# A change to a kernel

A Trainium2 kernel in raw Bass. Each change is traced through the code before it is run; then its result is given, and at the end why.

## The inputs

From the reference program:

~~~python
D_MODEL = 1024
BATCH = 1
SEQ = 512
DEPTH = 1
GRID_W = 64
MEM_LEN = 256
N_BRANCHES = 3
RET_HEADS = 4
RET_QK_DIM = 128
RET_V_DIM = 256
RET_CHUNK = 128
ROPE_BASE = 10000.0
NA_HEADS = 8
NA_HEAD_DIM = 64
NA_ROWS = 8
NA_COLS = 16
XA_HEADS = 4
XA_HEAD_DIM = 128
MOE_GROUPS = 4
MOE_EXPERTS_PER_GROUP = 4
MOE_TOP_K = 2
MOE_D_FF = 512
RMS_EPS = 1e-6
GN_EPS = 1e-5
RET_QK_WIDTH = RET_HEADS * RET_QK_DIM
RET_V_WIDTH = RET_HEADS * RET_V_DIM
NA_WIDTH = NA_HEADS * NA_HEAD_DIM
XA_WIDTH = XA_HEADS * XA_HEAD_DIM
IN_SPLITS = (RET_QK_WIDTH, RET_QK_WIDTH, RET_V_WIDTH, RET_V_WIDTH, NA_WIDTH, NA_WIDTH, NA_WIDTH, XA_WIDTH, N_BRANCHES * D_MODEL)
IN_WIDTH = 2 * RET_QK_WIDTH + 2 * RET_V_WIDTH + 3 * NA_WIDTH + XA_WIDTH + N_BRANCHES * D_MODEL
DEPTH_2 = 2
CTX_LEN = 256
ROPE_THETA = 10000.0
EPS = 1e-6
Q_BLOCK = 128
MLA_HEADS = 4
MLA_Q_RANK = 256
MLA_KV_RANK = 128
MLA_NOPE = 64
MLA_ROPE = 32
MLA_V = 64
DIFF_HEADS = 4
DIFF_QK = 32
DIFF_V = 2 * DIFF_QK
GQA_HEADS = 8
def setup_inputs(seed=0):
    out = dict(first_inputs(seed))
    for name, value in second_inputs(seed + 1).items():
        if name != "x":
            out[name + "_2"] = value
    return out
def setup_inputs(seed=0):
    import zlib
    import numpy as np
    out = dict(_drawn_inputs(seed))
    spreads = {}
    factors = {'ret_norm_gain': 14.223,
     'na_rpb': 12.648,
     'g_mem': 8.0,
     'b_router_group': 26.715,
     'b_router_expert': 22.706,
     'g_final': 2.79,
     'g_attn_pre_2': 3.048,
     'g_mla_q_2': 8.0,
     'g_mla_kv_2': 6.485,
     'lambda_q2_2': 4.429,
     'lambda_k2_2': 7.562,
     'g_diff_sub_2': 24.024,
     'g_gqa_q_2': 8.0,
     'g_gqa_k_2': 8.0,
     'g_ffn_post_2': 2.897,
     'g_ffn': 5.349,
     'g_attn_post_2': 4.95,
     'lambda_q1_2': 8.0,
     'lambda_k1_2': 8.0}
    for name, (base, spread) in spreads.items():
        noise = np.random.default_rng([zlib.crc32(name.encode()), seed]).standard_normal(out[name].shape)
        drawn = base * np.exp(spread * noise) if base else spread * noise
        out[name] = jnp.asarray(drawn.astype(out[name].dtype))
    for name, factor in factors.items():
        out[name] = (out[name] * factor).astype(out[name].dtype)
    return out
~~~

## The kernel

This version passes the check below. Parts that the changes do not touch are left out, as marked.

~~~python
import math
from contextlib import ExitStack, contextmanager
import numpy as np
import concourse.bass as bass
from concourse import mybir
P = 128
D = 1024
KT = D // P
SEQ = 512
CTX = 256
ALL = SEQ + CTX
F32 = mybir.dt.float32
# ... lines 13 to 17 left out
CHUNK = BLOCKS * P
RING = 3
# ... lines 20 to 23 left out
HT = HIDDEN // P
PART = 4
FFN_LOOPS, LAST_PART = HT // PART, HT % PART
HALF = 8
SPLITS = 3
FFN_HALVES = 3 * HT
LAYERS = 2
MLA_H, DIFF_H, GQA_H = 4, 4, 8
# ... lines 32 to 38 left out
MOE_FIRST = 96
GROUPS, IN_GROUP = 4, EXPERTS // 4
EXPERT_CHUNKS = 3 * D * D_FF // (P * CHUNK)
UNIT_CHUNKS = IN_GROUP * EXPERT_CHUNKS
UNITS = SEQ // P + GROUPS - 1
FFN_FIRST = [MOE_FIRST + UNITS * UNIT_CHUNKS + l * (12 + FFN_HALVES // 2) + 12 for l in range(LAYERS)]
SLOTS = (UNITS + 1) * P
def param_layout():
    at, out = 0, {}
# ... lines 48 to 58 left out
    at, out = 0, {}
# ... lines 60 to 65 left out
class Signal:
    def __init__(self, nc, ctx, name, known):
        self.name, self.sem = name, ctx.enter_context(nc.semaphore(name))
        self.n, self.points, self.new, self.known = 0, {}, [], known.get(name)
    def on(self, *key, also=None):
        self.n += 1
        for k in (key, also):
            if k is not None:
                assert k not in self.points, k
                self.points[k] = (self.n, 0, 1)
                self.new.append(k)
        return self.sem, 1
    def at(self, *key, i=None):
        if self.known is None:
            return self.sem, 1
        first, step, trips = self.known[key]
        if i is None:
            return self.sem, first + step * (trips - 1)
        return self.sem, i * step + first
# ... lines 85 to 98 left out
        self.block = 0
def program(nc, ins, out, known):
# ... lines 101 to 104 left out
    with ExitStack() as ctx:
        def sb(name, *shape):
            return ctx.enter_context(nc.sbuf_tensor(name, [P, *shape], F32))
        def sem(name):
            return ctx.enter_context(nc.semaphore(name))
        ring = sb("ring", RING, CHUNK)
# ... lines 111 to 126 left out
        h_round = nc.alloc_sbuf_tensor_at("h_round", [P, KT, ALL], F32R, offset=h_at)
# ... lines 128 to 170 left out
        slot_row = area(22528, SLOTS)
        mla_q, mla_k = area(0, 4, ALL), area(3072, 4, ALL)
        diff_q, diff_k = area(6144, 2, ALL), area(7680, 2, ALL)
        gqa_q, gqa_k = area(9216, 4, ALL), area(12288, ALL)
# ... lines 175 to 178 left out
        q_low, kv_low, k_pe = area(16896, 2, ALL), area(18432, ALL), area(19200, ALL)
        w_small = area(19968, 2 * 384 + 512)
        trig = area(23040, 4, SEQ)
# ... lines 182 to 189 left out
        h_rest, h_low = pair(0, KT, ALL)
        _, hid_high = pair(6144, PART, ALL)
        hid_rest, hid_low = pair(6144 + PART * ALL, PART, ALL)
        _, w_high = pair(12288, SPLITS, HALF * P)
        _, w_low = pair(12288 + SPLITS * HALF * P, SPLITS, HALF * P)
        ffn_y = area(18432, KT, ALL)
        R, at = {"rank": cc("rank").rearrange("p (t n) -> p t n", t=4)}, 64
# ... lines 197 to 210 left out
        loaded = [sem(f"chunk_loaded{r}") for r in range(RING)]
        inputs_loaded = sem("inputs_loaded")
        context_loaded = sem("context_loaded")
        slots_loaded = sem("slots_loaded")
        late_loaded = sem("late_loaded")
        stored = sem("stored")
        streamed, summed, scored = signal("pe", "streamed"), signal("pe", "summed"), signal("pe", "scored")
        turned, attended, multiplied = signal("pe", "turned"), signal("pe", "attended"), signal("pe", "multiplied")
        squared, rooted, exped = signal("act", "squared"), signal("act", "rooted"), signal("act", "exped")
# ... lines 220 to 225 stand in the diff
        ends = {}
        known_ends = known.get("ends")
        seen = {}
        def stage(name, e, wait=True):
            before = seen.setdefault(name, [0, {}])
            n = before[0]
            before[0] += 1
            ends[(name, n)] = [s.n for s in signals[name]]
            if known_ends is None or not wait:
                return
            for other in ("pe", "act", "dve"):
                for s, value in zip(signals[other], known_ends[(other, n)]):
                    if value > before[1].get(s.name, 0):
                        e.wait_ge(s.sem, value)
                        before[1][s.name] = value
        block = ctx.enter_context(nc.Block())
        @block.sync
        def _(sp):
            for dst, src in ((x[:, :, 0:SEQ], ins["xT"]), (x[:, :, SEQ:ALL], ins["memT"]), (par[:], ins["par"]),
                             (con[:], ins["con"]), (trig128, ins["trig128"]), (dist, ins["dist"]),
                             (rpb, ins["rpb"]), (w_router[:], ins["w_router"])):
                sp.dma_start(dst, src).then_inc(inputs_loaded, 16)
            def load(n, source, i=None):
                sp.dma_start(ring[:, n % RING], source).then_inc(loaded[n % RING], 16)
            for n in range(MOE_FIRST):
                if n >= RING:
                    sp.wait_ge(*streamed.at("chunk", n - RING))
                load(n, stream[n])
            def unit_chunk(group, j):
                return stream[group * UNIT_CHUNKS + (MOE_FIRST + j)]
            sp.wait_ge(*small.at("unit groups"))
            group = sp.value_load(unit_group[0:1, 0:1], min_val=0, max_val=GROUPS - 1)
            for j in range(UNIT_CHUNKS):
                n = MOE_FIRST + j
                sp.wait_ge(*(streamed.at("chunk", n - RING, i=0) if j >= RING else streamed.at("chunk", n - RING)))
                load(n, unit_chunk(group, j))
            with sp.Fori(1, UNITS) as i:
                group = sp.value_load(unit_group[0:1, bass.ds(i, 1)], min_val=0, max_val=GROUPS - 1)
                for j in range(UNIT_CHUNKS):
                    n = MOE_FIRST + j
                    if j >= RING:
                        sp.wait_ge(*streamed.at("chunk", n - RING, i=i))
                    else:
                        sp.wait_ge(*streamed.at("chunk", n + UNIT_CHUNKS - RING, i=i - 1))
                    load(n, unit_chunk(group, j))
            after = MOE_FIRST + UNITS * UNIT_CHUNKS
            for n in range(after, n_chunks + (UNITS - GROUPS) * UNIT_CHUNKS):
                last = n - RING
                layer = [l for l in range(LAYERS) if FFN_FIRST[l] <= last < FFN_FIRST[l] + FFN_HALVES // 2]
                if layer:
                    sp.wait_ge(low_split, FFN_HALVES * layer[0] + 2 * (last - FFN_FIRST[layer[0]]) + 2)
                elif last < after:
                    sp.wait_ge(*streamed.at("chunk", last - (UNITS - 1) * UNIT_CHUNKS))
                else:
                    sp.wait_ge(*streamed.at("chunk", last))
                load(n, stream[n - (UNITS - GROUPS) * UNIT_CHUNKS])
# ... lines 282 to 313 stand in the diff
            return [dict(src=[src(k, c0, cn) for k in range(nk)], ones=mean_of, inv=1.0 / n, write=write,
                         piece=(c0, cn), parts=parts) for c0, cn in pieces]
        def slots(jobs):
            at, user, out_ = 0, {}, []
            for j, job in enumerate(jobs):
# ... lines 319 to 326 left out
        def norm_pe(pe, tag, jobs, square_at=None):
# ... lines 328 to 340 left out
        def norm_act(act, tag, jobs, ready=None):
            for j in range(len(jobs) + 1):
# ... lines 343 to 352 left out
                if j >= 1:
# ... lines 354 to 358 left out
                    nc.scalar.activation(std[0:parts, (j - 1) % 2, 0:cn], ps[0:parts, (j - 1) % 2, 0:cn], ACT.Sqrt,
                                         bias=cols[0:parts, job.get("eps", 0):job.get("eps", 0) + 1],
                                         scale=job["inv"]).then_inc(*rooted.on(tag, j - 1))
        def norm_dve(dve, tag, jobs):
            for j, job in enumerate(jobs):
                cn, parts = job["piece"][1], job["parts"]
                dve.wait_ge(*rooted.at(tag, j))
                if j >= 2:
                    dve.wait_ge(*normed.at(tag, j - 2, "end"))
                r = rstd[0:parts, j % 2, 0:cn]
# ... lines 369 to 389 stand in the diff
                c0, cn = piece
                job = job_of[tag][j]
                for k in range(KT):
                    nc.vector.scalar_tensor_tensor(out=job["src"][k], in0=job["src"][k], scalar=gain(k, c0), in1=r,
                                                   op0=ALU.mult, op1=ALU.mult).then_inc(*normed.on(tag, j, k))
                for k in range(KT):
                    dve.wait_ge(*normed.at(tag, j, k))
                    nc.vector.tensor_tensor(x[:, k, c0:c0 + cn], x[:, k, c0:c0 + cn], job["src"][k], ALU.add)\
                        .then_inc(*normed.on(tag, j, "end" if k == KT - 1 else f"added{k}"))
# ... lines 399 to 402 left out
        def hs(k, c0, cn):
            return h[:, k, c0:c0 + cn]
        job_of["norm_x"] = norm_jobs(xs, KT, SEQ_ONLY, ones, D, write_scaled(hs, lambda k, c0: pc("g_mix", k)))
        job_of["norm_x"] += norm_jobs(xs, KT, [(SEQ, CTX)], ones, D,
                                      write_scaled(hs, lambda k, c0: pc("g_mem", k), final="norm_mem done"))
        job_of["norm_moe"] = norm_jobs(xs, KT, SEQ_ONLY, ones, D, write_scaled(hs, lambda k, c0: pc("g_ffn", k)))
        job_of["norm_first"] = norm_jobs(xs, KT, SEQ_ONLY, ones, D, write_scaled(xs, lambda k, c0: pc("g_final", k)))
        job_of["ret_norm"] = [dict(src=[ret_y[:, 2 * hd + e, :] for e in range(2)], ones=ones, inv=1.0 / 256, eps=1,
                                   piece=(0, SEQ), parts=P,
                                   write=write_scaled(lambda k, c0, cn, hd=hd: ret_y[:, 2 * hd + k, :],
                                                      lambda k, c0, hd=hd: pc("ret_gain", 2 * hd + k)))
                              for hd in range(RET_HEADS)]
        def scal(kind, k, c0):
            a = 8 + (kind * 2 + (1 if c0 >= SEQ else 0)) * 8 + k
            return cols[:, a:a + 1]
        def mod(l, which, k, c0):
            return mods[:, l * 48 + which * 8 + k, (1 if c0 >= SEQ else 0):(2 if c0 >= SEQ else 1)]
# ... lines 420 to 430 stand in the diff
                return q_low[:, k, c0:c0 + cn]
            def kv(k, c0, cn):
                return kv_low[:, c0:c0 + cn]
            jobs = norm_jobs(kv, 1, BOTH, ones, 128, write_scaled(kv, lambda k, c0, l=l: pc(f"mla_kv{l}")))
            jobs += norm_jobs(low, 2, own, ones, 256, write_scaled(low, lambda k, c0, l=l: pc(f"mla_q{l}", k)))
            for t in range(4):
                def gq(k, c0, cn, t=t):
                    return gqa_q[:, t, c0:c0 + cn]
                jobs += norm_jobs(gq, 1, own, ones64, 64, write_scaled(gq, lambda k, c0, l=l: pc(f"gqa_q{l}")))
            def gk(k, c0, cn):
                return gqa_k[:, c0:c0 + cn]
            jobs += norm_jobs(gk, 1, BOTH, ones64, 64, write_scaled(gk, lambda k, c0, l=l: pc(f"gqa_k{l}")))
            job_of["low", l] = jobs
            jobs = []
# ... lines 445 to 453 left out
        def take(pe, i=None, first=0, count=1):
            b = chunks.block
            n, o = b // BLOCKS, b % BLOCKS
            if o == 0:
                if i is None:
                    pe.wait_ge(loaded[n % RING], 16 * (n // RING + 1))
                else:
                    pe.wait_ge(loaded[n % RING], i * (16 * UNIT_CHUNKS // RING) + 16 * (n // RING + 1))
# ... lines 462 to 465 left out
        def group(pe, key, banks, rhs, K, pieces, out_cols=None, i=None):
            for k in range(K):
                w = take(pe, i)
                for pi, (c0, cn) in enumerate(pieces):
# ... lines 470 to 472 left out
                    if k == K - 1:
                        mm.then_inc(*streamed.on(*key, pi, also=also))
                    elif also:
                        mm.then_inc(*streamed.on(*also))
        def after_norm(pe, tag, shifted=False):
# ... lines 478 to 484 stand in the diff
            for pi, (c0, cn) in enumerate(pieces):
                for t, key in enumerate(keys):
                    for k in range(KT):
                        if t == 0:
                            ready(k, pi)
# ... lines 490 to 492 left out
                    mm.then_inc(*streamed.on(*key, pi, also=chunk_end() if last else None))
# ... lines 494 to 516 left out
        def project_move(engine, which, tag, ms, pieces_of, dst):
            for g, m, pi, c0, cn in tiles(ms, pieces_of):
                if g % 2 != which:
                    continue
                engine.wait_ge(*streamed.at(tag, m, pi))
                d, s = dst(m, c0, cn, ps[:, g % 8, 0:cn])
                if which == 0:
                    nc.scalar.activation(d, s, ACT.Copy).then_inc(*act_moved.on(tag, g))
                else:
                    nc.vector.tensor_copy(d, s).then_inc(*dve_moved.on(tag, g))
        def values_pe(pe, tag, token_tiles, lhs, nb, g0=0):
            start = chunks.block
            taken = [take(pe, count=nb) for _ in range(KT)]
            for t in range(token_tiles):
                if g0 + t >= 8:
                    pe.wait_ge(*moved_at(tag, g0 + t - 8))
                for k in range(KT):
# ... lines 534 to 536 left out
                    if t == token_tiles - 1 and k < KT - 1 and used % BLOCKS == 0:
                        mm.then_inc(*streamed.on("chunk", used // BLOCKS - 1))
                mm.then_inc(*streamed.on(tag, g0 + t, also=chunk_end() if t == token_tiles - 1 else None))
        def values_move(engine, which, tag, token_tiles, dst, width, g0=0):
            for t in range(token_tiles):
                if (g0 + t) % 2 != which:
                    continue
                engine.wait_ge(*streamed.at(tag, g0 + t))
                s = ps[:, (g0 + t) % 8, 0:width]
                if which == 0:
                    nc.scalar.activation(dst(t), s, ACT.Copy).then_inc(*act_moved.on(tag, g0 + t))
# ... lines 548 to 716 left out
        WIN_AT = [min(max(16 * t - 8, 0), GRID_W - WIN) for t in range(4)]
# ... lines 718 to 722 left out
        def na_bias(u):
            hd, t = u // 4, u % 4
            shift = WIN_AT[t] - 16 * t + 15 + 1
# ... lines 726 to 753 left out
        KINDS = [("mla", hd, 96 ** -0.5) for hd in range(MLA_H)] + [("gqa", hd, 64 ** -0.5) for hd in range(GQA_H)] + \
                [("diff", hd, 32 ** -0.5) for hd in range(2 * DIFF_H)]
        def block2_attention(l, on_context):
# ... lines 757 to 759 left out
            def score(u, k0, kn):
                kind, hd, _ = KINDS[u // per_head]
                q, k, _, _ = head_parts(kind, hd)
# ... lines 763 to 770 left out
            def dest(n):
                _, _, _, (buf, tile, half) = head_parts(*KINDS[n][:2])
                a = half * 64
                return buf[a:a + 64, tile, q0:q0 + width], ps[a:a + 64, 6 + n % 2, 0:width]
            return Attention(("heads", l, on_context), len(KINDS), per_head, keys, lambda u: KINDS[u // per_head][2],
                             score, mix, dest, prob, prob_t)
        attentions = {l: [block2_attention(l, c) for c in ([False, True] if l < LAYERS - 1 else [False])]
                      for l in range(LAYERS)}
        rope1 = [(ret_q[:, t, :], 0, P, "rot128", trig128[:, 0, :], trig128[:, 1, :]) for t in range(4)]
        rope1 += [(ret_k[:, t, :], 0, P, "rot128", trig128[:, 0, :], trig128[:, 1, :]) for t in range(4)]
# ... lines 781 to 797 stand in the diff
                dve.wait_ge(*multiplied.at(tag, j))
# ... lines 799 to 806 stand in the diff
            return lambda m, c0, cn, s: (flat[m][:, c0:c0 + cn], s)
        def na_store(m, c0, cn, s):
            d = (na_q, na_k, na_v)[m // 4][:, m % 4, :]
            return d.rearrange("p (w r) -> p r w", r=GRID_H), s.rearrange("p (r w) -> p r w", w=GRID_W)
        def in2_store(m, c0, cn, s):
            flat = [q_low[:, 0], q_low[:, 1], diff_q[:, 0], diff_q[:, 1]] + [gqa_q[:, t] for t in range(4)] + \
                   [kv_low, k_pe, diff_k[:, 0], diff_k[:, 1], gqa_k]
# ... lines 814 to 816 left out
        def in2_pieces(l):
            return lambda m: SEQ_ONLY if m < 8 and l == LAYERS - 1 else BOTH
# ... lines 819 to 827 left out
            plain["out2", l] = (KT, KT, hs, own, to_tiles(attn_y))
        def run_plain(e, which, tag, ready=None):
            ms, K, rhs, pieces_of, dst = plain[tag]
# ... lines 831 to 844 left out
        def run_values(e, which, tag):
            n, lhs, nb, dst = value_stages[tag]
# ... lines 847 to 852 left out
        def lifts(l):
            own = BOTH if l < LAYERS - 1 else SEQ_ONLY
            jobs = []
# ... lines 856 to 865 left out
        def lift_pe(pe, l):
            jobs = lifts(l)
# ... lines 868 to 873 left out
        def lift_move(e, which, l):
            jobs = lifts(l)
# ... lines 876 to 899 left out
        def ffn_part_pe(pe, l, part, n, i, own):
# ... lines 901 to 907 left out
            for t in range(n):
                for b, what in enumerate(("gate", "up")):
# ... lines 910 to 919 left out
                    for pi, mm in enumerate(ends_):
                        last = pi == len(ends_) - 1
                        mm.then_inc(*streamed.on("ffn", l, part, what, t, pi, also=("half", l, part, q) if last else None))
            for m in range(KT):
                if m >= 4:
                    wait_down(m - 4, part, i)
                for k in range(n):
# ... lines 927 to 930 left out
                    if m == 0:
                        for pi in range(len(own)):
                            pe.wait_ge(*when(fused, i, "ffn", l, part, "low", k, pi))
                    ends_ = split_products(pe, [2 * (m % 4) + pi for pi in range(len(own))], q, block_ % HALF,
                                           hid_high[:, k, :], hid_low[:, k, :], own, k == 0, k == n - 1)
                for pi, mm in enumerate(ends_):
                    last = pi == len(ends_) - 1 and block_ % HALF == HALF - 1
                    mm.then_inc(*streamed.on("ffn", l, part, "down", m, pi, also=("half", l, part, q) if last else None))
        def high_part(act, l, q, i, free):
            c = FFN_FIRST[l] + q // 2
            value = 16 * (c // RING + 1)
            act.wait_ge(loaded[c % RING], i * (16 * 3 * PART // 2 // RING) + value if i is not None else value)
# ... lines 943 to 945 left out
            nc.scalar.activation(w_high[:, q % SPLITS, :], ring[:, c % RING, a:a + HALF * P], ACT.Copy)\
                .then_inc(high_split, 1)
        def ffn_part_act(act, l, part, n, i, own):
            first = 0 if part == "loop" else 12 * FFN_LOOPS
            for q in range(3 * n):
# ... lines 951 to 953 left out
                if t < n:
                    for pi, (c0, cn) in enumerate(own):
                        if q % 2 == 0:
                            act.wait_ge(*when(streamed, i, "ffn", l, part, "gate", t, pi))
                            if t >= 2:
                                act.wait_ge(*when(fused, i, "ffn", l, part, t - 2, pi))
                            nc.scalar.activation(tmp[:, 2 * (t % 2) + pi, 0:cn], ps[:, 4 * (t % 2) + pi, 0:cn], ACT.Silu)\
                                .then_inc(*gated.on("ffn", l, part, t, pi))
                        else:
                            act.wait_ge(*when(fused, i, "ffn", l, part, t, pi))
                            nc.scalar.activation(hid_high[:, t, c0:c0 + cn], hid_rest[:, t, c0:c0 + cn], ACT.Copy)\
                                .then_inc(*act_moved.on("ffn", l, part, "high", t, pi))
        def ffn_part_dve(dve, l, part, n, i, own):
            for t in range(n):
                for pi, (c0, cn) in enumerate(own):
                    dve.wait_ge(*when(gated, i, "ffn", l, part, t, pi))
                    dve.wait_ge(*when(streamed, i, "ffn", l, part, "up", t, pi))
                    nc.vector.tensor_tensor(hid_rest[:, t, c0:c0 + cn], tmp[:, 2 * (t % 2) + pi, 0:cn],
                                            ps[:, 4 * (t % 2) + 2 + pi, 0:cn], ALU.mult)\
                        .then_inc(*fused.on("ffn", l, part, t, pi))
                for pi, (c0, cn) in enumerate(own):
                    dve.wait_ge(*when(act_moved, i, "ffn", l, part, "high", t, pi))
                    nc.vector.tensor_tensor(hid_low[:, t, c0:c0 + cn], hid_rest[:, t, c0:c0 + cn],
                                            hid_high[:, t, c0:c0 + cn].bitcast(F32), ALU.subtract)\
                        .then_inc(*fused.on("ffn", l, part, "low", t, pi))
            for m in range(KT):
                for pi, (c0, cn) in enumerate(own):
                    dve.wait_ge(*when(streamed, i, "ffn", l, part, "down", m, pi))
# ... lines 982 to 987 stand in the diff
                stage("pe", pe, wait)
            pe.wait_ge(inputs_loaded, 16 * 8)
            norm_pe(pe, "norm_x", job_of["norm_x"])
            begin(wait=False)
            run_plain(pe, "pe", "ret_qk", after_norm(pe, "norm_x"))
# ... lines 993 to 997 left out
            rope_pe(pe, "rope1", rope1)
            begin()
            for hd in range(RET_HEADS):
                for jt in range(4):
                    if hd:
                        pe.wait_ge(*fused.at("decayed", hd - 1, jt))
                    pe.matmul(ps[:, jt, :], ret_k[:, hd, jt * P:(jt + 1) * P], ret_q[:, hd, :], start=True, stop=True)\
                        .then_inc(*scored.on("ret", hd, jt))
                for e in range(2):
                    if hd:
                        pe.wait_ge(*act_moved.at("ret_y", hd - 1, e))
                    for jt in range(4):
                        pe.wait_ge(*fused.at("decayed", hd, jt))
# ... lines 1011 to 1211 left out
        def _(act):
# ... lines 1213 to 1251 left out
            for w in range(0, 8, 2):
                act.wait_ge(*turned.at("windows", w))
                nc.scalar.activation(na_win[:, w, :], ps[:, w, :], ACT.Copy).then_inc(*act_moved.on("windows", w))
# ... lines 1255 to 1276 left out
            for g in range(8):
                act.wait_ge(*turned.at("h_tok", g))
                nc.scalar.activation(h_tok[:, g // 2, (g % 2) * 512:(g % 2) * 512 + 512], ps[:, 4 + g % 4, :], ACT.Copy)\
                    .then_inc(*act_moved.on("h_tok", g))
            act.wait_ge(*attended.at("gather", "first", 0))
            nc.scalar.activation(unit_h[:, 0:4, :].rearrange("p a b -> p (a b)"), ps[:, 7, :], ACT.Copy)\
                .then_inc(*act_moved.on("gather", "first"))
            begin()
            with repeated(act, UNITS, signals["act"]) as i:
                for e in range(IN_GROUP):
                    act.wait_ge(*streamed.at("moe", "gate", e, i=i))
                    if e >= 2:
                        act.wait_ge(*fused.at("moe", "hid", e - 2, i=i))
                    nc.scalar.activation(tmp[:, e % 2, :], ps[:, 2 * (e % 2), :], ACT.Silu).then_inc(*gated.on("moe", e))
                    if e >= 1:
                        act.wait_ge(*turned.at("moe", e - 1, i=i))
                        nc.scalar.activation(hid_t[:, (e - 1) % 2].rearrange("p a b -> p (a b)"), ps[:, 4, :], ACT.Copy)\
                            .then_inc(*act_moved.on("moe", "hid_t", e - 1))
                act.wait_ge(*attended.at("gather", "next", 0, i=i))
                nc.scalar.activation(unit_h[:, 0:4, :].rearrange("p a b -> p (a b)"), ps[:, 7, :], ACT.Copy)\
                    .then_inc(*act_moved.on("gather", "next"))
                e = IN_GROUP - 1
                act.wait_ge(*turned.at("moe", e, i=i))
                nc.scalar.activation(hid_t[:, e % 2].rearrange("p a b -> p (a b)"), ps[:, 4, :], ACT.Copy)\
                    .then_inc(*act_moved.on("moe", "hid_t", e))
                act.wait_ge(*streamed.at("moe", "down", 0, i=i))
                nc.scalar.activation(unit_y[:, bass.ds(i * D, 512)], ps[:, 5, :], ACT.Copy).then_inc(*act_moved.on("moe", "y"))
# ... lines 1304 to 1306 left out
            begin()
            for l in range(LAYERS):
                own = BOTH if l < LAYERS - 1 else SEQ_ONLY
                if l == 0:
                    act.wait_ge(context_loaded, 16)
# ... lines 1312 to 1317 stand in the diff
                run_values(act, 0, ("diff_v", l))
                begin()
                run_values(act, 0, ("gqa_v", l))
                begin()
                norm_act(act, ("low", l), job_of["low", l])
# ... lines 1323 to 1328 stand in the diff
                    begin()
                begin()
                norm_act(act, ("diff", l), job_of["diff", l])
                begin()
                run_plain(act, 0, ("out2", l))
                begin(wait=False)
                norm_act(act, ("attn_post", l), job_of["attn_post", l], moved_ready(("out2", l), len(own)))
                begin(wait=False)
# ... lines 1337 to 1345 stand in the diff
                with repeated(act, FFN_LOOPS, signals["act"]) as i:
                    ffn_part_act(act, l, "loop", PART, i, own)
                ffn_part_act(act, l, "last", LAST_PART, None, own)
                begin(wait=False)
                norm_act(act, ("ffn_post", l), job_of["ffn_post", l], lambda j, k: dve_moved.at("ffn", l, "last", k, j))
                begin(wait=False)
        @block.vector
        def _(dve):
            def begin(wait=True):
                stage("dve", dve, wait)
            def then(instruction, *key):
                instruction.then_inc(*small.on(*key))
                dve.wait_ge(*small.at(*key))
# ... lines 1359 to 1365 left out
            nc.vector.tensor_scalar(one_e, e_, 1.0, None, ALU.add).then_inc(*small.on("one plus"))
# ... lines 1367 to 1369 left out
            then(nc.vector.tensor_tensor(d_, d_, eq_, ALU.add), "lg", 2)
            then(nc.vector.reciprocal(d_, d_), "lg", 3)
            dve.wait_ge(*exped.at("decay log"))
            then(nc.vector.tensor_tensor(ln_e, ln_e, eq_, ALU.add), "lg", 4)
            then(nc.vector.tensor_tensor(d_, d_, e_, ALU.mult), "lg", 5)
            then(nc.vector.tensor_tensor(d_, d_, ln_e, ALU.mult), "lg", 6)
            then(nc.vector.tensor_scalar(t_, pc("decay", 0, 8), 0.0, None, ALU.min), "lg", 7)
            then(nc.vector.tensor_tensor(route[:, 56:64], t_, d_, ALU.subtract), "lg", 8)
            lg = route[:, 56:64]
            run_plain(dve, 1, "ret_qk")
            begin()
            run_values(dve, 1, "ret_v0")
# ... lines 1382 to 1388 stand in the diff
                    dve.wait_ge(*exped.at("ret", hd - 1))
                nc.vector.tensor_scalar(ret_t, dist[:, 1, :], lg[:, 4 + hd:5 + hd], None, ALU.mult)\
                    .then_inc(*fused.on("backward", hd))
                dve.wait_ge(*fused.at("backward", hd))
                nc.vector.scalar_tensor_tensor(out=ret_t, in0=dist[:, 0, :], scalar=lg[:, hd:hd + 1], in1=ret_t,
                                               op0=ALU.mult, op1=ALU.add).then_inc(*fused.on("exponent", hd))
                dve.wait_ge(*exped.at("ret", hd))
                for jt in range(4):
# ... lines 1397 to 1400 left out
                    nc.vector.scalar_tensor_tensor(out=ret_s[:, jt, :], in0=ps[:, jt, :], scalar=128 ** -0.5,
                                                   in1=ret_e[:, hd % 2, a:a + SEQ], op0=ALU.mult, op1=ALU.mult)\
                        .then_inc(*fused.on("decayed", hd, jt))
            begin()
            for hd in range(RET_HEADS):
                dve.wait_ge(*summed.at("ret_mean", hd))
                for e in range(2):
                    nc.vector.scalar_tensor_tensor(out=ret_y[:, 2 * hd + e, :], in0=ps[:, hd, :], scalar=-1.0 / 256,
                                                   in1=ret_y[:, 2 * hd + e, :], op0=ALU.mult, op1=ALU.add)\
                        .then_inc(*fused.on("centred", hd, e))
# ... lines 1411 to 1413 left out
            for m in range(8):
                dve.wait_ge(*gated.at("ret_gate", m))
                nc.vector.tensor_tensor(ret_y[:, m, :], ret_y[:, m, :], tmp[:, m, :], ALU.mult).then_inc(*fused.on("ret_gated", m))
# ... lines 1417 to 1421 left out
            for w in range(1, 8, 2):
                dve.wait_ge(*turned.at("windows", w))
                nc.vector.tensor_copy(na_win[:, w, :], ps[:, w, :]).then_inc(*dve_moved.on("windows", w))
# ... lines 1425 to 1439 left out
            for m in range(KT):
                dve.wait_ge(*streamed.at("mix_out", m, 0))
                nc.vector.tensor_tensor(x[:, m, 0:SEQ], x[:, m, 0:SEQ], ps[:, m, :], ALU.add).then_inc(*dve_moved.on("mix_out", m))
# ... lines 1443 to 1508 left out
            dve.wait_ge(*multiplied.at("slot weights"))
            nc.vector.tensor_copy(R["w"], ps[:, 3, 0:4 * UNITS]).then_inc(*small.on("slot weights"))
            dve.wait_ge(*attended.at("gather", "first", 1))
            nc.vector.tensor_copy(unit_h[:, 4:8, :].rearrange("p a b -> p (a b)"), ps[:, 0, :])\
                .then_inc(*dve_moved.on("gather", "first"))
# ... lines 1514 to 1517 left out
            with repeated(dve, UNITS, signals["dve"]) as i:
                for e in range(IN_GROUP):
                    dve.wait_ge(*gated.at("moe", e, i=i))
                    dve.wait_ge(*streamed.at("moe", "up", e, i=i))
                    nc.vector.scalar_tensor_tensor(out=hid[:, e % 2, :], in0=tmp[:, e % 2, :],
                                                   scalar=R["w"][:, bass.ds(i * 4 + e, 1)],
                                                   in1=ps[:, 2 * (e % 2) + 1, :], op0=ALU.mult, op1=ALU.mult)\
                        .then_inc(*fused.on("moe", "hid", e))
                dve.wait_ge(*attended.at("gather", "next", 1, i=i))
                nc.vector.tensor_copy(unit_h[:, 4:8, :].rearrange("p a b -> p (a b)"), ps[:, 0, :])\
                    .then_inc(*dve_moved.on("gather", "next"))
                dve.wait_ge(*streamed.at("moe", "down", 1, i=i))
                nc.vector.tensor_copy(unit_y[:, bass.ds(i * D + 512, 512)], ps[:, 6, :]).then_inc(*dve_moved.on("moe", "y"))
            begin()
            for m in range(KT):
                dve.wait_ge(*attended.at("put", m))
                nc.vector.tensor_tensor(x[:, m, 0:SEQ], x[:, m, 0:SEQ], ps[:, m, :], ALU.add)\
                    .then_inc(*dve_moved.on("moe result", m, also=("moe done",) if m == KT - 1 else None))
# ... lines 1536 to 1538 left out
            for l in range(LAYERS):
# ... lines 1540 to 1551 left out
                if l == 0:
                    dve.wait_ge(context_loaded, 16)
# ... lines 1554 to 1556 left out
                then(nc.vector.tensor_scalar(cols[:, 7:8], cols[:, 7:8], -LAM_INIT[l], None, ALU.add), "lambda", l, 1)
                then(nc.vector.tensor_scalar(cols[:, 6:7], pc(f"diff_sub{l}"), 1.0 - LAM_INIT[l], None, ALU.mult),
# ... lines 1559 to 1562 left out
                run_values(dve, 1, ("diff_v", l))
                begin()
                run_values(dve, 1, ("gqa_v", l))
                begin()
                norm_dve(dve, ("low", l), job_of["low", l])
                begin()
# ... lines 1569 to 1578 stand in the diff
                    begin()
                for t in range(2):
                    w = ALL if l < LAYERS - 1 else SEQ
                    nc.vector.scalar_tensor_tensor(out=out_1[:, t, 0:w], in0=out_2[:, t, 0:w], scalar=cols[:, 7:8],
                                                   in1=out_1[:, t, 0:w], op0=ALU.mult, op1=ALU.add)\
                        .then_inc(*fused.on("difference", l, t))
# ... lines 1585 to 1587 left out
                run_plain(dve, 1, ("out2", l))
                begin()
                norm_dve(dve, ("attn_post", l), job_of["attn_post", l])
                begin()
                gains(0, f"ffn_pre{l}", 4, 1.0, "ffn_pre", l)
                gains(1, f"ffn_post{l}", 5, 0.0, "ffn_post", l)
                norm_dve(dve, ("ffn_pre", l), job_of["ffn_pre", l])
# ... lines 1595 to 1602 stand in the diff
                    ffn_part_dve(dve, l, "loop", PART, i, own)
                ffn_part_dve(dve, l, "last", LAST_PART, None, own)
                begin()
                norm_dve(dve, ("ffn_post", l), job_of["ffn_post", l])
                begin()
            normed.points[("final",)] = (normed.n, 0, 1)
# ... lines 1609 to 1618 left out
def _stream(a):
# ... lines 1620 to 1641 left out
    for l in range(LAYERS):
        v = a["w_in_2"][l]
        k_pe = np.zeros((D, P), v.dtype)
# ... lines 1645 to 1689 left out
def _constants():
# ... lines 1691 to 1714 left out
    def trig(ang):
# ... lines 1716 to 1719 left out
    both = []
# ... lines 1721 to 1725 left out
    return {"con": con, "slot_row": np.tile(np.arange(SLOTS, dtype=f), (P, 1)), "dist": dist, "trig128": trig128, "trig": np.stack(both, axis=1)}
# ... lines 1727 to 1730 left out
    at = first[:, None, None] + 465 * np.arange(NA_HEADS)[None, :, None] + np.arange(RPB_RUN)[None, None, :]
# ... lines 1732 to 1734 left out
def kernel(**inputs):
# ... lines 1736 to 1745 left out
    def build(known):
        nc = bacc.Bacc("TRN2", target_bir_lowering=False, num_devices=1)
        ins = {n: nc.dram_tensor(f"in_{n}", v.shape, mybir.dt.from_np(v.dtype), kind="ExternalInput").ap()
# ... lines 1749 to 1751 left out
    _, counted = build({})
# ... lines 1753 to 1757 left out
~~~

## The check

Each version is built for the chip and then run in the instruction-level simulator with its race detector on. The run must end, and the outputs must be finite and agree with the reference within bounds. A version can fail by a data race, a semaphore race, a deadlock, NaN or inf, wrong values, a read of memory that it has not written, or a refusal by the build. The simulator fills memory that was never written with NaN and refuses most reads of bytes that still belong to an earlier tile.

## Change 1, to the kernel above

~~~diff
--- before.py
+++ after.py
@@ -220,6 +220,7 @@
         act_moved, gated = signal("act", "act_moved"), signal("act", "gated")
         high_split, low_split = sem("high_split"), sem("low_split")
         cleared = sem("cleared")
+        cosines = sem("cosines")
         normed, inverted, maxed = signal("dve", "normed"), signal("dve", "inverted"), signal("dve", "maxed")
         dve_moved, fused, scaled = signal("dve", "dve_moved"), signal("dve", "fused"), signal("dve", "scaled")
         small, roped = signal("dve", "small"), signal("dve", "roped")
@@ -282,32 +283,6 @@
             sp.wait_ge(*normed.at("final"))
             sp.dma_start(out, x[:, :, 0:SEQ]).then_inc(stored, 16)
             sp.wait_ge(stored, 16)
-        @block.gpsimd
-        def _(pool):
-            pool.wait_ge(*normed.at("norm_mem done"))
-            nc.gpsimd.dma_start(x[:, :, SEQ:ALL], ins["ctxT"]).then_inc(context_loaded, 16)
-            pool.wait_ge(*normed.at("norm_moe", 0, "end"))
-            nc.gpsimd.dma_start(slot_row, ins["slot_row"]).then_inc(slots_loaded, 16)
-            pool.wait_ge(*dve_moved.at("moe done"))
-            nc.gpsimd.dma_start(trig, ins["trig"]).then_inc(late_loaded, 16)
-            nc.gpsimd.dma_start(w_small, ins["w_small"][0]).then_inc(late_loaded, 16)
-            def low_parts(l, i, count):
-                for q in range(count):
-                    c = FFN_FIRST[l] + q // 2
-                    pool.wait_ge(high_split, (i * 12 if i is not None else 12 * FFN_LOOPS) + (FFN_HALVES * l + q + 1))
-                    a = (q % 2) * HALF * P
-                    nc.gpsimd.tensor_tensor(w_low[:, q % SPLITS, :], ring[:, c % RING, a:a + HALF * P],
-                                            w_high[:, q % SPLITS, :].bitcast(F32), ALU.subtract).then_inc(low_split, 1)
-            for l in range(LAYERS):
-                pool.wait_ge(*streamed.at(("out2", l), 0, 0))
-                nc.gpsimd.memset(ffn_y, 0.0).then_inc(cleared, 1)
-                with pool.Fori(0, FFN_LOOPS) as i:
-                    low_parts(l, i, 3 * PART)
-                low_parts(l, None, 3 * LAST_PART)
-                if l < LAYERS - 1:
-                    pool.wait_ge(*normed.at(("ffn_post", l), 1, "end"))
-                    nc.gpsimd.dma_start(w_small, ins["w_small"][l + 1]).then_inc(late_loaded, 16)
-                    nc.gpsimd.dma_start(trig, ins["trig"]).then_inc(late_loaded, 16)
         SEQ_ONLY = [(0, SEQ)]
         BOTH = [(0, SEQ), (SEQ, CTX)]
         def norm_jobs(src, nk, pieces, mean_of, n, write, parts=P):
@@ -369,21 +344,16 @@
                 nc.vector.reciprocal(r, std[0:parts, j % 2, 0:cn]).then_inc(*inverted.on(tag, j))
                 dve.wait_ge(*inverted.at(tag, j))
                 job["write"](dve, tag, j, job["piece"], r)
-        def write_scaled(dst, gain, shift=None, final=None):
+        def write_scaled(dst, gain, final=None):
             def write(dve, tag, j, piece, r):
                 c0, cn = piece
                 job = job_of[tag][j]
                 nk = len(job["src"])
                 for k in range(nk):
-                    key = (tag, j, "end") if k == nk - 1 and not shift else (tag, j, k)
+                    key = (tag, j, "end") if k == nk - 1 else (tag, j, k)
                     nc.vector.scalar_tensor_tensor(out=dst(k, c0, cn), in0=job["src"][k], scalar=gain(k, c0), in1=r,
                                                    op0=ALU.mult, op1=ALU.mult)\
                         .then_inc(*normed.on(*key, also=(final,) if final and k == nk - 1 else None))
-                if shift:
-                    for k in range(nk):
-                        dve.wait_ge(*normed.at(tag, j, k))
-                        nc.vector.tensor_scalar(dst(k, c0, cn), dst(k, c0, cn), shift(k, c0), None, ALU.add)\
-                            .then_inc(*normed.on(tag, j, "end" if k == nk - 1 else f"shifted{k}"))
             return write
         def write_residual(gain):
             def write(dve, tag, j, piece, r):
@@ -420,11 +390,11 @@
         for l in range(LAYERS):
             own = BOTH if l < LAYERS - 1 else SEQ_ONLY
             job_of["attn_pre", l] = norm_jobs(xs, KT, BOTH, ones, D, write_scaled(
-                hs, lambda k, c0: scal(0, k, c0), lambda k, c0, l=l: mod(l, 0, k, c0)))
+                hs, lambda k, c0: scal(0, k, c0)))
             job_of["attn_post", l] = norm_jobs(lambda k, c0, cn: attn_y[:, k, c0:c0 + cn], KT, own, ones, D,
                                                write_residual(lambda k, c0: scal(1, k, c0)))
             job_of["ffn_pre", l] = norm_jobs(xs, KT, own, ones, D, write_scaled(
-                lambda k, c0, cn: h_rest[:, k, c0:c0 + cn], lambda k, c0: scal(0, k, c0), lambda k, c0, l=l: mod(l, 3, k, c0)))
+                lambda k, c0, cn: h_rest[:, k, c0:c0 + cn], lambda k, c0: scal(0, k, c0)))
             job_of["ffn_post", l] = norm_jobs(lambda k, c0, cn: ffn_y[:, k, c0:c0 + cn], KT, own, ones, D,
                                               write_residual(lambda k, c0: scal(1, k, c0)))
             def low(k, c0, cn):
@@ -478,7 +448,10 @@
             for j in range(max(0, len(job_of[tag]) - 2), len(job_of[tag])):
                 pe.wait_ge(*rooted.at(tag, j))
             def ready(k, pi):
-                pe.wait_ge(*normed.at(tag, pi, "end" if k == KT - 1 else f"shifted{k}" if shifted else k))
+                if shifted:
+                    pe.wait_ge(*act_moved.at("shifted", tag, pi, k))
+                else:
+                    pe.wait_ge(*normed.at(tag, pi, "end" if k == KT - 1 else k))
             return ready
         def first_chunk(pe, keys, banks, rhs, pieces, ready):
             w = [[take(pe) for _ in range(KT)] for _ in keys]
@@ -781,17 +754,23 @@
         def full(kind, buf):
             return buf, 0, P, "rot64" if kind == "large" else "rot32", *(trig[:, (0 if kind == "large" else 2) + j, :]
                                                                          for j in range(2))
-        rope2 = [full("large", gqa_q[:, t, 0:SEQ]) for t in range(4)] + [full("large", gqa_k[:, 0:SEQ])]
+        rope2 = [(k_pe[:, 0:SEQ], 64, 32, "rot32", trig[:, 2, :], trig[:, 3, :])]
+        rope2 += [full("large", gqa_q[:, t, 0:SEQ]) for t in range(4)] + [full("large", gqa_k[:, 0:SEQ])]
         rope2 += [full("small", b[:, t, 0:SEQ]) for b in (diff_q, diff_k) for t in range(2)]
         rope2 += [(b, 64, 32, "rot32", trig[:, 2, :], trig[:, 3, :])
-                  for b in [k_pe[:, 0:SEQ]] + [mla_q[:, t, 0:SEQ] for t in range(4)]]
+                  for b in [mla_q[:, t, 0:SEQ] for t in range(4)]]
         def rope_pe(pe, tag, jobs):
             for j, (a, p0, n, m, c, s) in enumerate(jobs):
                 if j >= 8:
                     pe.wait_ge(*roped.at(tag, "sine", j - 8))
                 pe.matmul(ps[p0:p0 + n, j % 8, :], cc(m)[p0:p0 + n, p0:p0 + n], a[p0:p0 + n], start=True, stop=True)\
                     .then_inc(*multiplied.on(tag, j))
-        def rope_dve(dve, tag, jobs):
+        def rope_pool(pool, tag, jobs):
+            for j, (a, p0, n, m, c, s) in enumerate(jobs):
+                a = a[p0:p0 + n]
+                pool.wait_ge(*multiplied.at(tag, j))
+                nc.gpsimd.tensor_tensor(a, a, c[p0:p0 + n], ALU.mult).then_inc(cosines, 1)
+        def rope_dve(dve, tag, jobs, done):
             for j, (a, p0, n, m, c, s) in enumerate(jobs):
                 a = a[p0:p0 + n]
                 t = tmp[p0:p0 + n, j % 4, :]
@@ -799,8 +778,8 @@
                 if j >= 4:
                     dve.wait_ge(*roped.at(tag, "sum", j - 4))
                 nc.vector.tensor_tensor(t, ps[p0:p0 + n, j % 8, :], s[p0:p0 + n], ALU.mult).then_inc(*roped.on(tag, "sine", j))
-                nc.vector.tensor_tensor(a, a, c[p0:p0 + n], ALU.mult).then_inc(*roped.on(tag, "cosine", j))
-                dve.wait_ge(*roped.at(tag, "cosine", j))
+                dve.wait_ge(*roped.at(tag, "sine", j))
+                dve.wait_ge(cosines, done + j + 1)
                 nc.vector.tensor_tensor(a, a, t, ALU.add).then_inc(*roped.on(tag, "sum", j))
         def to_tiles(*bufs):
             flat = [b[:, t, :] for b in bufs for t in range(b.shape[1])]
@@ -982,6 +961,35 @@
                     nc.vector.tensor_tensor(ffn_y[:, m, c0:c0 + cn], ffn_y[:, m, c0:c0 + cn],
                                             ps[:, 2 * (m % 4) + pi, 0:cn], ALU.add)\
                         .then_inc(*dve_moved.on("ffn", l, part, m, pi))
+        @block.gpsimd
+        def _(pool):
+            pool.wait_ge(*normed.at("norm_mem done"))
+            nc.gpsimd.dma_start(x[:, :, SEQ:ALL], ins["ctxT"]).then_inc(context_loaded, 16)
+            rope_pool(pool, "rope1", rope1)
+            pool.wait_ge(*normed.at("norm_moe", 0, "end"))
+            nc.gpsimd.dma_start(slot_row, ins["slot_row"]).then_inc(slots_loaded, 16)
+            pool.wait_ge(*dve_moved.at("moe done"))
+            nc.gpsimd.dma_start(trig, ins["trig"]).then_inc(late_loaded, 16)
+            nc.gpsimd.dma_start(w_small, ins["w_small"][0]).then_inc(late_loaded, 16)
+            def low_parts(l, i, count):
+                for q in range(count):
+                    c = FFN_FIRST[l] + q // 2
+                    pool.wait_ge(high_split, (i * 12 if i is not None else 12 * FFN_LOOPS) + (FFN_HALVES * l + q + 1))
+                    a = (q % 2) * HALF * P
+                    nc.gpsimd.tensor_tensor(w_low[:, q % SPLITS, :], ring[:, c % RING, a:a + HALF * P],
+                                            w_high[:, q % SPLITS, :].bitcast(F32), ALU.subtract).then_inc(low_split, 1)
+            for l in range(LAYERS):
+                pool.wait_ge(late_loaded, 16 * (2 + 2 * l))
+                rope_pool(pool, ("rope2", l), rope2)
+                pool.wait_ge(*streamed.at(("out2", l), 0, 0))
+                nc.gpsimd.memset(ffn_y, 0.0).then_inc(cleared, 1)
+                with pool.Fori(0, FFN_LOOPS) as i:
+                    low_parts(l, i, 3 * PART)
+                low_parts(l, None, 3 * LAST_PART)
+                if l < LAYERS - 1:
+                    pool.wait_ge(*normed.at(("ffn_post", l), 1, "end"))
+                    nc.gpsimd.dma_start(w_small, ins["w_small"][l + 1]).then_inc(late_loaded, 16)
+                    nc.gpsimd.dma_start(trig, ins["trig"]).then_inc(late_loaded, 16)
         @block.tensor
         def _(pe):
             def begin(wait=True):
@@ -1312,6 +1320,11 @@
                 norm_act(act, ("attn_pre", l), job_of["attn_pre", l], x_ready(("ffn_post", l - 1)) if l else None)
                 act.wait_ge(*multiplied.at("lambda", l))
                 nc.scalar.activation(cols[:, 4:6], ps[:, 7, 0:2], ACT.Exp).then_inc(*exped.on("lambda", l))
+                for j, (c0, cn) in enumerate(BOTH):
+                    for k in range(KT):
+                        act.wait_ge(*normed.at(("attn_pre", l), j, "end" if k == KT - 1 else k))
+                        nc.scalar.activation(hs(k, c0, cn), hs(k, c0, cn), ACT.Identity, bias=mod(l, 0, k, c0))\
+                            .then_inc(*act_moved.on("shifted", ("attn_pre", l), j, k))
                 begin()
                 run_plain(act, 0, ("in2", l))
                 begin()
@@ -1323,6 +1336,9 @@
                 begin()
                 lift_move(act, 0, l)
                 begin()
+                act.wait_ge(*roped.at(("rope2", l), "sum", 0))
+                for hd in range(MLA_H):
+                    nc.scalar.activation(mla_k[64:96, hd, :], k_pe[64:96, :], ACT.Copy).then_inc(*act_moved.on("k_pe", l, hd))
                 begin()
                 for a in attentions[l]:
                     attend_act(act, a)
@@ -1337,9 +1353,9 @@
                 norm_act(act, ("ffn_pre", l), job_of["ffn_pre", l], x_ready(("attn_post", l)))
                 for j, (c0, cn) in enumerate(own):
                     for k in range(KT):
-                        act.wait_ge(*normed.at(("ffn_pre", l), j, "end" if k == KT - 1 else f"shifted{k}"))
-                        nc.scalar.activation(h_round[:, k, c0:c0 + cn], h_rest[:, k, c0:c0 + cn], ACT.Copy)\
-                            .then_inc(*act_moved.on("h_high", l, j, k))
+                        act.wait_ge(*normed.at(("ffn_pre", l), j, "end" if k == KT - 1 else k))
+                        nc.scalar.activation(h_round[:, k, c0:c0 + cn], h_rest[:, k, c0:c0 + cn], ACT.Identity,
+                                             bias=mod(l, 3, k, c0)).then_inc(*act_moved.on("h_high", l, j, k))
                 begin()
                 high_part(act, l, 0, None, None)
                 high_part(act, l, 1, None, None)
@@ -1382,7 +1398,7 @@
             begin()
             run_values(dve, 1, "ret_v1")
             begin()
-            rope_dve(dve, "rope1", rope1)
+            rope_dve(dve, "rope1", rope1, 0)
             begin()
             for hd in range(RET_HEADS):
                 if hd:
@@ -1569,10 +1585,7 @@
                 lift_move(dve, 1, l)
                 begin()
                 dve.wait_ge(late_loaded, 16 * (2 + 2 * l))
-                rope_dve(dve, ("rope2", l), rope2)
-                dve.wait_ge(*roped.at(("rope2", l), "sum", 9))
-                for hd in range(MLA_H):
-                    nc.vector.tensor_copy(mla_k[64:96, hd, :], k_pe[64:96, :]).then_inc(*dve_moved.on("k_pe", l, hd))
+                rope_dve(dve, ("rope2", l), rope2, len(rope1) + l * len(rope2))
                 begin()
                 for a in attentions[l]:
                     attend_dve(dve, a)
@@ -1595,8 +1608,10 @@
                 for j, (c0, cn) in enumerate(own):
                     for k in range(KT):
                         dve.wait_ge(*act_moved.at("h_high", l, j, k))
-                        nc.vector.tensor_tensor(h_low[:, k, c0:c0 + cn], h_rest[:, k, c0:c0 + cn],
-                                                h_round[:, k, c0:c0 + cn].bitcast(F32), ALU.subtract).then_inc(*fused.on("h_low", l, j, k))
+                        nc.vector.scalar_tensor_tensor(
+                            out=h_low[:, k, c0:c0 + cn], in0=h_rest[:, k, c0:c0 + cn], scalar=mod(l, 3, k, c0),
+                            in1=h_round[:, k, c0:c0 + cn].bitcast(F32), op0=ALU.add, op1=ALU.subtract)\
+                            .then_inc(*fused.on("h_low", l, j, k))
                 begin()
                 dve.wait_ge(cleared, l + 1)
                 with repeated(dve, FFN_LOOPS, signals["dve"]) as i:
~~~

### Trace

1. Hunks in order.
- New semaphore `cosines`.
- The gpsimd block is removed from its early place and written again later.
- `write_scaled` loses `shift`; keys become `(tag, j, k)` and `"end"` on the scaling instruction.
- `attn_pre` and `ffn_pre` jobs lose their shift argument.
- `after_norm.ready` with `shifted` waits on `act_moved("shifted", tag, pi, k)`.
- `rope2` reordered: `k_pe` is job 0 (was 9); still 1+5+4+4 = 14 jobs.
- New `rope_pool` (cosine multiply in place on GpSimd); `rope_dve` gains `done` and waits on `roped "sine"` and `cosines`.
- New gpsimd block: adds `rope_pool` for rope1 and rope2, and a wait on `late_loaded`.
- ScalarE adds the shift to `h` (attn_pre), copies `k_pe` into `mla_k`, and forms `h_round` with a bias.
- DVE: `done` values, `k_pe` copies removed, `h_low` becomes a `scalar_tensor_tensor`.

2. Counts on `cosines`. Pool increments once per job: rope1 gives 1..8, rope2 layer 0 gives 9..22, layer 1 gives 23..36. DVE waits `done + j + 1`: rope1 j=0 → 1, j=7 → 8; layer 0 `done` = 8, j=0 → 9, j=13 → 22; layer 1 `done` = 22, j=0 → 23, j=13 → 36. They agree. Only GpSimd increments it, and the Trainium skill page "GPSIMD Engine Reference" says each core takes instructions in order and an instruction completes when all eight cores are done, so value n names job n.

3. Does the in-place cosine overtake a reader of `a`? PE reads `a` in the rotation matmul and increments `multiplied(tag, j)`; pool has `pool.wait_ge(*multiplied.at(tag, j))` before writing `a`. The last writers of `a` (projection moves, the `low` norm, `lift_move`) finished before PE's matmul by its stage wait, which pool inherits through `multiplied`. DVE's `a = a + t` follows `wait_ge(cosines, ...)` and `roped "sine"`; the second replaces the ordering of `t` that the cosine wait gave. `tmp[j % 4]` reuse keeps `roped "sum" j - 4`, bank `j % 8` keeps `roped "sine" j - 8`. Value: a·c + rot(a)·s, as before.

4. Operands on GpSimd. `a` and `c` are SBUF fp32; no PSUM. For `p0=64, n=32` out, in0 and `c[64:96]` all start at partition 64. Jobs touch distinct buffers or slices, so consecutive pool instructions share no written bytes. For rope1, `trig128` arrives under `inputs_loaded`; PE waits `16 * 8` at its start and pool follows PE through `multiplied`. For rope2, `pool.wait_ge(late_loaded, 16 * (2 + 2 * l))` is 32, then 64, each the full count of DMAs issued so far, equal to DVE's wait.

5. Pool order and deadlock. After the `ctxT` DMA, pool waits on `multiplied("rope1", 0..7)`; PE needs nothing from pool to issue them, and 8 jobs need no `j >= 8` wait. For rope2, PE job 8 waits on sine 0, DVE job 0 sum waits `cosines` 9, which needs only `multiplied` 0. PE job 13 needs sine 5, which needs sums up to 4, cosines up to 13, matmuls 0..4. No cycle. The `trig` reload for layer 1 waits on `normed(("ffn_post", 0), 1, "end")`, which follows DVE's wait on `cosines` 22, so pool's reads of `trig` are over. `ffn_y` at 18432.. covers `k_pe` and `trig`; the memset waits on `streamed(("out2", l), 0, 0)`, several stage barriers after the rope stage.

6. The moved block's waits: `norm_mem done`, `norm_moe end`, `moe done`, `high_split`, `streamed out2`, `ffn_post end` all reappear. Pool uses only `.at`, resolved from `known`, so its place in the trace does not alter counts.

7. `k_pe` copy on ScalarE. `roped(("rope2", l), "sum", 0)` is the `k_pe` job after reordering. It sits between the `begin()` after `lift_move` and the following `begin()`; the number of `begin()` calls is unchanged. `act_moved` is in `signals["act"]`, so the next stage wait on PE covers the four copies before attention reads `mla_k`. Context columns of `k_pe` came from the `in2` move stages earlier. No other job writes `k_pe[64:96]` or `mla_k` in the rope stage. Ordered.

8. attn_pre shift. DVE writes `hs(k)` and increments `normed(tag, j, k or "end")`; ScalarE waits on that key, adds `mod(l, 0, k, c0)` in place as a `[128,1]` bias, increments `act_moved("shifted", tag, j, k)`; PE's `ready(k, pi)` waits on the same key with `pi` = j in 0, 1. `norm_act` for both jobs precedes these waits, so `rooted` is delivered before DVE needs it. ScalarE first waits on `multiplied("lambda", l)`: if PE issued that after a `ready` wait there would be a cycle. The PE lines, and whether the call passes `shifted=True`, are left out. The printed ScalarE order puts lambda before the `begin()` of `in2`, so it belongs to the attn_pre stage. The writer of `mods` is also left out; DVE's scaling uses `scal`, built by `gains` before the norm, and ScalarE reads only after a `normed` wait. The old `ready` built the key `f"shifted{k}"` only under `shifted`, which attn_pre produced, so the flag has that user.

9. ffn_pre split. Before: `h_rest` = scaled + shift, `h_round` = round(`h_rest`), `h_low` = `h_rest` − `h_round`. Now `h_rest` = scaled, `h_round` = round(scaled + shift), `h_low` = (scaled + shift) − `h_round`, with `op0=add`, `op1=subtract` taking in1 last. Same values up to one fp32 rounding. `h_rest` and `h_low` come from one `pair(0, KT, ALL)`; if they alias, DVE's write still follows `act_moved("h_high", l, j, k)`, the end of ScalarE's read. Could another reader want the shifted `h_rest`? The printed uses are only these two. Bias column: `c0 >= SEQ` picks column 1 on both engines through the same `mod`. `h_round` overlays `h`; the earlier readers are those of the old copy at the same position. An F32R output with Identity and pointer bias: the Trainium skill page "ScalarE: Activation LUTs" lists identity in every table set and allows a per-partition bias pointer; on F32R output it does not say.

10. Keys that vanished: `"shifted{k}"` of `normed` and `roped "cosine"`, `dve_moved "k_pe"`, and `(tag, j, 7)` of `normed` for the norms that had a shift. The two printed users of the first are rewritten; the others have no printed user left. `x_ready` concerns `write_residual`, untouched.

11. Weighing. No printed line leaves an access unordered, the `cosines` counts match on all 36 jobs, and the arithmetic is preserved. The riskiest new access is GpSimd's in-place write of `a` between PE's read and DVE's sum, closed by `pool.wait_ge(*multiplied.at(tag, j))` and `dve.wait_ge(cosines, done + j + 1)`. Residual risk lies in the position of the lambda matmul and in build checks. The version is expected to pass.

Verdict before the run: it passes the check (chance of passing: 80 in 100).

### Result

The version failed with a data race.

~~~text
RaceCondition: Serialization hazard (Pool instruction with Q7 core 0 reading SBUF partitions 64-79 then Pool instruction with Q7 core 4 reading SBUF partitions 64-79): the earlier instruction is Pool instruction #18 and engine Pool is only synchronized with Pool instructions through #14 when the current instruction issues; two Q7 cores both reading, or both writing, the same 16 SBUF partitions at the same time can corrupt data and hang the Pool engine (seen on trn2 hardware). Make the Pool engine wait for the earlier instruction's completion before it issues the current one.
Earlier instruction:
I-933 :  PL TensorTensor wait:S[multiplied]>=36 out=[dt.float32@arena_set+1630976:[[25184, 32], [1, 512]]] in=[dt.float32@arena_set+1630976:[[25184, 32], [1, 512]], dt.float32@arena_set+1635840:[[25184, 32], [1, 512]]] op=AluOpType.mult  update:S[cosines]++1
Current instruction:
I-935 :  PL TensorTensor wait:S[multiplied]>=37 out=[dt.float32@arena_set+9216:[[25184, 128], [1, 512]]] in=[dt.float32@arena_set+9216:[[25184, 128], [1, 512]], dt.float32@arena_set+23040:[[25184, 128], [1, 512]]] op=AluOpType.mult  update:S[cosines]++1
~~~

## Trying a fix

The message names two cosine multiplies of rope_pool for rope2 of layer 0. The earlier, I-933, is job 0, `k_pe`: 32 partitions from offset 1630976, which is 64 * 25184 + 19200. The current, I-935, is job 1, `gqa_q` tile 0: 128 partitions from 9216. Q7 cores are counted from the operand's start partition, so core 0 reads partitions 64-79 in job 0 and core 4 reads them in job 1. Job 1 waits only for `multiplied` 37, a PE count, which says nothing of job 0's completion. The added `nc.gpsimd.tensor_tensor(a, a, ...)` therefore sets off the hazard; the jobs' disjoint bytes do not help. Job 9 (`diff_k`) to job 10 (`mla_q`, start 64) is the same slip, in both layers. A wait on the previous job's `cosines` count inside rope_pool covers every such pair.

~~~diff
--- before.py
+++ after.py
@@ -766,8 +766,10 @@
                 pe.matmul(ps[p0:p0 + n, j % 8, :], cc(m)[p0:p0 + n, p0:p0 + n], a[p0:p0 + n], start=True, stop=True)\
                     .then_inc(*multiplied.on(tag, j))
-        def rope_pool(pool, tag, jobs):
+        def rope_pool(pool, tag, jobs, done):
             for j, (a, p0, n, m, c, s) in enumerate(jobs):
                 a = a[p0:p0 + n]
                 pool.wait_ge(*multiplied.at(tag, j))
+                if j:
+                    pool.wait_ge(cosines, done + j)
                 nc.gpsimd.tensor_tensor(a, a, c[p0:p0 + n], ALU.mult).then_inc(cosines, 1)
         def rope_dve(dve, tag, jobs, done):
@@ -966,5 +968,5 @@
             pool.wait_ge(*normed.at("norm_mem done"))
             nc.gpsimd.dma_start(x[:, :, SEQ:ALL], ins["ctxT"]).then_inc(context_loaded, 16)
-            rope_pool(pool, "rope1", rope1)
+            rope_pool(pool, "rope1", rope1, 0)
             pool.wait_ge(*normed.at("norm_moe", 0, "end"))
             nc.gpsimd.dma_start(slot_row, ins["slot_row"]).then_inc(slots_loaded, 16)
@@ -981,5 +983,5 @@
             for l in range(LAYERS):
                 pool.wait_ge(late_loaded, 16 * (2 + 2 * l))
-                rope_pool(pool, ("rope2", l), rope2)
+                rope_pool(pool, ("rope2", l), rope2, len(rope1) + l * len(rope2))
                 pool.wait_ge(*streamed.at(("out2", l), 0, 0))
                 nc.gpsimd.memset(ffn_y, 0.0).then_inc(cleared, 1)
~~~

Before job j, `cosines` must reach done + j, exactly the increments of all earlier jobs, so no two cosine multiplies of a call overlap. Pool waits only for work it has already issued, so no cycle arises. Job 13 to the `ffn_y` memset, and the last low part to the next `k_pe` job, are ordered through DVE and PE. The remaining risk is a second fault behind the first, in the ScalarE shifts or the new `k_pe` copies, whose neighbours are left out. Chance of passing: 85 in 100.

The patched version passed the check.

The run confirms that the wait in `rope_pool` cures the reported race; the patched version was not run on a chip. The cosine multiplies stay on GpSimd. The wait also orders neighbours with the same start partition, all eight `rope1` jobs included, so that overlap is given up. The forecast's "Before job j" does not hold for job 0, where `if j:` skips the wait. Job 0 of each call and the memset are ordered by other waits instead, and the part of that order that runs through PE, around the memset and the low parts, rests on left-out lines.

## Why change 1 failed

The deciding rule comes from the message: two Q7 cores must not both read, or both write, the same 16 partitions at once, even where no bytes are shared. The Trainium skill page "GPSIMD Engine Reference" agrees that consecutive Pool instructions are no barrier between cores. In the earlier kernel VectorE did this multiply, and GpSimd's printed compute spanned all 128 partitions.

The message reports corruption and hangs on trn2.

The trace in hindsight. Step 4 went wrong: "Jobs touch distinct buffers or slices, so consecutive pool instructions share no written bytes." That is true, but it assumed that shared bytes are the only hazard between Pool neighbours. The same step noted `p0=64, n=32` without comparing it with the next job in the printed `rope2` list. Step 2 cited "GPSIMD Engine Reference" for completion and passed over its warning that the cores run ahead into the next instruction. Step 11's "No printed line leaves an access unordered" is therefore false.

Smaller slips in step 5: sine 5 needs matmuls 0..5, not 0..4, and `ffn_y` (18432..24576) covers `trig` (23040..25088) only in part. The `cosines` counts 8, 22, 36 of step 2 hold, and the patched version reuses them as `done + j`.

To carry over. When work moves to GpSimd, compare the start partition and partition count of each Pool instruction's operands, reads with reads and writes with writes, with those of the Pool instructions that may still be running, even where no bytes are shared. Where they overlap but start at different partitions, look for a wait, direct or through another engine, that puts the earlier instruction's completion before the later one's issue.
